# A change to a kernel

A Trainium2 kernel in raw Bass. Each change is traced through the code before it is run; then its result is given, and at the end why.

## The inputs

From the reference program:

~~~python
D_MODEL = 2048
BATCH = 1
SEQ = 256
DEPTH = 2
GRID_W = 64
CTX_LEN = 256
N_MIXERS = 2
N_HEADS = 16
N_KV_HEADS = 4
HEAD_DIM = D_MODEL // N_HEADS
KV_GROUP = N_HEADS // N_KV_HEADS
KV_DIM = N_KV_HEADS * HEAD_DIM
QKV_DIM = D_MODEL + 2 * KV_DIM
ROPE_THETA = 10000.0
Q_BLOCK = 128
N_FOURIER_GROUPS = 8
FOURIER_GROUP_DIM = D_MODEL // N_FOURIER_GROUPS
D_FF = 4 * D_MODEL
N_MOD = 6
EPS = 1e-6
N_ATTN_LAYERS = (DEPTH + N_MIXERS - 1) // N_MIXERS
N_FOURIER_LAYERS = DEPTH // N_MIXERS
kernel_name = "hybrid_gqa_fourier_dit_block"
_drawn_inputs = setup_inputs
def setup_inputs(seed: int = 0) -> dict:
    key = jax.random.key(seed)
    ks = jax.random.split(key, 16)
    f32 = jnp.float32
    def normal(k, shape, std):
        return jax.random.normal(k, shape, f32) * std
    return {
        "x": normal(ks[0], (BATCH, SEQ, D_MODEL), 1.0),
        "c": normal(ks[1], (BATCH, D_MODEL), 1.0),
        "ctx": normal(ks[2], (BATCH, CTX_LEN, D_MODEL), 1.0),
        "c_ctx": normal(ks[3], (D_MODEL,), 1.0),
        "ada_w": normal(ks[4], (DEPTH, D_MODEL, N_MOD * D_MODEL), 0.02),
        "ada_b": normal(ks[5], (DEPTH, N_MOD * D_MODEL), 0.05),
        "norm_mix_g": 1.0 + normal(ks[6], (DEPTH, D_MODEL), 0.02),
        "norm_mlp_g": 1.0 + normal(ks[7], (DEPTH, D_MODEL), 0.02),
        "attn_w_qkv": normal(ks[8], (N_ATTN_LAYERS, D_MODEL, QKV_DIM), D_MODEL ** -0.5),
        "attn_q_norm_g": 1.0 + normal(ks[9], (N_ATTN_LAYERS, HEAD_DIM), 0.02),
        "attn_k_norm_g": 1.0 + normal(ks[10], (N_ATTN_LAYERS, HEAD_DIM), 0.02),
        "attn_w_o": normal(ks[11], (N_ATTN_LAYERS, D_MODEL, D_MODEL), D_MODEL ** -0.5),
        "fourier_w_o": normal(ks[12], (N_FOURIER_LAYERS, D_MODEL, D_MODEL), D_MODEL ** -0.5),
        "mlp_w1": normal(ks[13], (DEPTH, D_MODEL, D_FF), D_MODEL ** -0.5),
        "mlp_w2": normal(ks[14], (DEPTH, D_FF, D_MODEL), D_FF ** -0.5),
        "final_norm_g": 1.0 + normal(ks[15], (D_MODEL,), 0.02),
    }
def setup_inputs(seed=0):
    import zlib
    import numpy as np
    out = dict(_drawn_inputs(seed))
    spreads = {}
    factors = {'norm_mix_g': 8.0,
     'norm_mlp_g': 2.786,
     'attn_q_norm_g': 8.0,
     'attn_k_norm_g': 8.0,
     'final_norm_g': 2.774}
    for name, (base, spread) in spreads.items():
        noise = np.random.default_rng([zlib.crc32(name.encode()), seed]).standard_normal(out[name].shape)
        drawn = base * np.exp(spread * noise) if base else spread * noise
        out[name] = __import__('jax').numpy.asarray(drawn.astype(out[name].dtype))
    for name, factor in factors.items():
        out[name] = (out[name] * factor).astype(out[name].dtype)
    return out
~~~

## The kernel

This version passes the check below. Parts that the changes do not touch are left out, as marked.

~~~python
from contextlib import ExitStack
import numpy as np
import concourse.bass as bass
from concourse import mybir
F32 = mybir.dt.float32
F32R = mybir.dt.float32r
ALU = mybir.AluOpType
ACT = mybir.ActivationFunctionType
AX_X = mybir.AxisListType.X
P = 128
D = 2048
KT = D // P
T = 256
# ... lines 14 to 22 left out
RAW = 3
SPLIT = 4
LOOKAHEAD = 4
QKV = 48
P_WO = (24, 168)
P_UP = (40, 184)
P_DOWN = (104, 248)
# ... lines 30 to 33 left out
COLS = {3: 0, 5: 1, 7: 2, 8: 3}
LAID = {3: 6, 5: 7, 7: 8, 8: 9}
FOURIER_STEPS = (1, 3, 4, 6, 7, 11, 13, 15, 19, 21, 23)
UP_STEPS = {0: (3, 4, 5), 1: (9,)}
# ... lines 38 to 43 stand in the diff
    return {6 * t: (9, t) for t in range(KT)}
# ... lines 45 to 101 left out
BLOCKED = (0, 2)
# ... lines 103 to 107 left out
def ops_at(q):
    return tuple((j, 1) for j in range(8)) if q in BLOCKED else ((0, 2), (2, 2), (4, 2), (6, 1), (7, 1))
def ops_before(q):
    return sum(len(ops_at(p)) for p in range(q))
# ... lines 112 to 125 stand in the diff
    stack = ExitStack()
    base = [(nc.sbuf_base + 31) // 32 * 32]
    def place(name, shape, dt, at):
        return nc.alloc_sbuf_tensor_at(name, shape, dt, offset=at)
    def sb(name, shape, dt=F32):
        at = base[0]
        base[0] += (int(np.prod(shape[1:])) * 4 + 31) // 32 * 32
        return place(name, shape, dt, at)
    x_tm = sb("x_tm", [P, 2, D])
    hh_at = base[0]
    hh = sb("hh", [P, KT, 2, T], F32R)
    xT = place("xT", [P, KT, 2, T], F32, hh_at)[:, :, 1, :]
    h_hi, h_lo = hh[:, :, 0, :], hh[:, :, 1, :]
    shared = base[0]
# ... lines 140 to 151 left out
    mod_col = sb("mod_col", [P, 192])
# ... lines 153 to 158 left out
    ss = sb("ss", [P, 10])
    rstd = sb("rstd", [P, 2, 2])
    ss_in = sb("ss_in", [P, 16])
    rst_in = sb("rst_in", [P, 4, 2])
# ... lines 163 to 168 stand in the diff
            return ada_raw[:, slot, :] if slot < 2 else g_row[:, :]
        return spare[slot - 3][:, :]
# ... lines 171 to 193 left out
    probT = place("probT", [P, 2, 4, T], F32, shared + 24576)
    prob = place("prob", [P, 3, 2 * T], F32, shared + 32768)
    nmax = place("nmax", [P, 32, 4], F32, shared + 38912)
    sum_down = place("sum_down", [P, D], F32, shared + 36864)
# ... lines 198 to 208 stand in the diff
    later_lo = place("later_lo", [P, 2, NC], F32R, ada_raw_at + 8192)
    gated = place("gated", [P, 2, 1024], F32, shared)
    junk = place("junk", [P, 1024], F32, shared + 45056)
    late_row = place("late_row", [P, D], F32, shared + 8192)
# ... lines 213 to 216 left out
    ps = stack.enter_context(nc.psum_tensor("ps", [P, 8, 512], F32))
    def sem(name):
        return stack.enter_context(nc.semaphore(name))
# ... lines 220 to 264 left out
    row_ready = sem("row_ready")
# ... lines 266 to 269 left out
    slice_done = sem("slice_done")
    ada_used = sem("ada_used")
    mod_ready = sem("mod_ready")
# ... lines 273 to 277 left out
    a_ready = sem("a_ready")
# ... lines 279 to 282 left out
    dve_step = sem("dve_step")
# ... lines 284 to 294 left out
    x_blk = sem("x_blk")
# ... lines 296 to 300 left out
    xT_ready = sem("xT_ready")
    hT_ready = sem("hT_ready")
    h16_ready = sem("h16_ready")
    h16_first = sem("h16_first")
    first_shaped = sem("first_shaped")
    hl_ready = sem("hl_ready")
    hl_first = sem("hl_first")
# ... lines 308 to 314 left out
    dft_hi_ready = sem("dft_hi_ready")
# ... lines 316 to 321 stand in the diff
    y_ready = sem("y_ready")
# ... lines 323 to 342 left out
    def w_slot(s):
        for l in range(2):
            i = s - 2 * P_DOWN[l] - 120
# ... lines 346 to 353 stand in the diff
        if q in BLOCKED:
            return j % 2, j // 2, WO_BANKS[j]
        return j // 4, j % 4, 4 * (1 - j // 4) + j % 4
    block = stack.enter_context(nc.Block())
    @block.sync
    def _(sp):
        def load_piece(piece, src):
            if piece >= RAW:
                sp.wait_ge(lo_ready, 2 * (piece - RAW) + 2)
            sp.dma_start(raw[:, piece % RAW, :, :], src).then_inc(raw_in[piece % RAW], 16)
        def load_columns(piece, src):
            if piece >= RAW:
                sp.wait_ge(lo_ready, 2 * (piece - RAW) + 2)
            dst = raw[:, piece % RAW, :, :].rearrange("p h (k n) -> p (h k) n", k=2)
            sp.dma_start(dst, src).then_inc(raw_in[piece % RAW], 16)
        def load_first(piece):
            if piece >= RAW:
                sp.wait_ge(lo_ready, 2 * (piece - RAW) + 2)
            sp.dma_start(raw[:, piece % RAW, :, :], wqkv_first[piece // 3, piece % 3]).then_inc(raw_in[piece % RAW], 16)
        def load_bias(v):
            lay, m = SUMS[v]
            for j in range(4):
                at = m * D + 512 * j
# ... lines 377 to 398 left out
        for b in range(4):
            for q in range(4):
                load_columns(P_WO[0] + 4 * b + q, wo_v[b, q])
                if (b, q) == (0, 3):
                    sp.wait_ge(head_sq_done, 48)
                    load_bias(0)
                if (b, q) == (1, 0):
                    sp.wait_ge(ada_mm, tensor_count(5))
                    spread_row(0, range(4))
        for l in range(2):
# ... lines 409 to 412 left out
            for b in range(16):
                for q in range(4):
                    load_columns(P_UP[l] + 4 * b + q, w1_v[l][b, q])
# ... lines 416 to 422 stand in the diff
        def store(tt, b):
            sp.dma_start(out[0, tt * P:(tt + 1) * P, 512 * b:512 * (b + 1)],
                         y_rows[:, tt, 512 * b:512 * (b + 1)]).then_inc(out_done, 16)
        for b in range(4):
            sp.wait_ge(fin_act, b + 1)
            store(0, b)
        for b in range(2):
            sp.wait_ge(fin_dve, b + 1)
            store(1, b)
            sp.wait_ge(fin_act, 5 + b)
            store(1, 2 + b)
        sp.wait_ge(out_done, 16 * 8)
    @block.gpsimd
    def _(pool):
        def load_start(n):
# ... lines 438 to 441 left out
            if n < 8:
                dst, src = ring(start_slot(n)).rearrange("p (k c) -> p k c", k=8), first_v[n // 4, n % 4 // 2, n % 2]
            else:
                dst, src = ring(start_slot(n)).rearrange("p (k c) -> p k c", k=4), start_v[n // 8, n % 8 // 4, n % 4]
# ... lines 446 to 499 left out
    def _(act):
        def split_hi(s):
            piece = s // 2
            act.wait_ge(raw_in[piece % RAW], 16 * (piece // RAW + 1))
            down = [s - 2 * first for first in P_DOWN if 120 <= s - 2 * first < 128]
            if down and down[0] >= 124:
                act.wait_ge(slice_done, s - 2 * SPLIT + 1 - QKV)
            elif down and down[0] < 122:
                act.wait_ge(slice_done, s - down[0] + 112 - QKV)
            elif down:
                act.wait_ge(ada_used, summed_before(8 * KT if s < 2 * P_UP[1] else 10 * KT))
            elif s >= QKV + SPLIT:
                act.wait_ge(slice_done, s - SPLIT + 1 - QKV)
            elif s >= SPLIT:
                act.wait_ge(prod_done, slot_used(s - SPLIT))
            act.activation(w_slot(s)[0], raw[:, piece % RAW, s % 2, :], ACT.Copy).then_inc(hi_ready, 1)
# ... lines 516 to 519 left out
        for tt in range(2):
# ... lines 521 to 670 left out
        def row_out(i, blocks, bank0):
            for b in blocks:
                act.wait_ge(row_T, row_full(i))
                act.activation(sum_of(i)[:, 512 * b:512 * (b + 1)], ps[:, bank0 + b, :], ACT.Copy).then_inc(row_ready, 1)
# ... lines 675 to 720 left out
        def square_banks(q, j, n):
            tt, nb, bank = bank_at(q, j)
            op, base = ops_at(q).index((j, n)), ops_before(q)
            act.wait_ge(x_blk, 8 * q + j + n)
            if q in BLOCKED:
                if base + op >= 2:
                    act.wait_ge(sq_done, base + max(op - 1, 0))
                part, at = nb, 512 * (op % 2)
            else:
                act.wait_ge(sq_done, base + min(op, 3))
                part, at = op - 2 * tt, 512 * (j % 2) if n == 1 else 0
            if q and part == 0:
                act.wait_ge(root_ready, 2 * (q - 1) + tt + 1)
            act.activation(junk[:, at:at + 512 * n], x_tm[:, tt, 512 * nb:512 * (nb + n)], ACT.Square, scale=D ** -0.5,
                           accum_out=ss[:, 5 * tt + 1 + part:5 * tt + 2 + part]).then_inc(sq_done, 1)
        def root_of(q, tt):
            count, n = ((7, 4), (8, 4))[tt] if q in BLOCKED else ((2, 2), (5, 3))[tt]
            act.wait_ge(sq_done, ops_before(q) + count)
            act.wait_ge(ss_ready, 2 * q + tt + 1)
# ... lines 740 to 750 stand in the diff
                    if k == 0:
                        continue
                    act.wait_ge(first_shaped, q // 2 + 1)
                act.activation(hT[:, i % 4, k, :], ps[:, bank, k * T:(k + 1) * T], ACT.Identity, bias=shift[:, kt:kt + 1],
                               scale=a_col[:, q + 2, kt:kt + 1]).then_inc(hT_ready, 1)
        def scaled(tt, blocks):
            act.wait_ge(inverted, tt + 3)
# ... lines 758 to 774 stand in the diff
                root_of(q, 0)
            if next_first:
                split_hi(next_first)
# ... lines 778 to 780 left out
            if q == 2:
                act.wait_ge(rows_T, LAID[8] - 5)
                act.activation(ada_rows[:, :], ps[:, 2, :], ACT.Copy).then_inc(rows_copied, 1)
            square_banks(q, 7, 1)
            root_of(q, 1)
            if q in BLOCKED:
# ... lines 787 to 816 stand in the diff
                    split_hi(60 + i)
                    if i in (2, 3, 10, 11, 18, 19):
# ... lines 819 to 827 left out
            shift = mod_col[:, 96 * l + 48:96 * l + 64]
# ... lines 829 to 861 left out
            def u_hi(i):
# ... lines 863 to 866 left out
                slot = 2 * (i % 8)
# ... lines 868 to 877 left out
            for s in range(124):
# ... lines 879 to 882 left out
                split_hi(first + s + LOOKAHEAD)
                if l == 0 and s == 88:
                    act.wait_ge(ulo_ready, 18)
# ... lines 886 to 892 stand in the diff
                if l == 1 and s == 80:
# ... lines 894 to 897 left out
    def _(dve):
        def split_lo(s):
            dve.wait_ge(hi_ready, s + 1)
            hi, lo = w_slot(s)
            nc.vector.tensor_tensor(lo, raw[:, s // 2 % RAW, s % 2, :], hi.bitcast(F32), ALU.subtract).then_inc(lo_ready, 1)
        def ada_step(v, t):
            i = KT * v + t
            n = summed_before(i)
            slot = vector_slot(i)
            dve.wait_ge(ada_in[slot], 16 * vector_count(i))
            if t == 0:
                before = {4: 3, 5: 4, 6: 5}.get(v)
                if v == 3:
                    dve.wait_ge(ada_mm, folded(2))
                if before in GATES:
                    dve.wait_ge(gate_T, GATES[before] + 1)
                if before in ROWS:
                    dve.wait_ge(row_T, row_full(before))
                if before in LAID:
                    dve.wait_ge(rows_T, LAID[before] - 5)
                elif before in COLS:
                    dve.wait_ge(col_T, COLS[before] + 1)
                if v == 7:
                    dve.wait_ge(ulo_ready, 22)
            if n > 0:
                dve.wait_ge(ada_used, n)
            col = silu[:, t, 0:1]
            if t == 0:
                ins = nc.vector.tensor_scalar(sum_of(v)[:, :], ring(slot), col, None, ALU.mult)
            else:
                ins = nc.vector.scalar_tensor_tensor(sum_of(v)[:, :], ring(slot), col, sum_of(v)[:, :],
                                                     ALU.mult, ALU.add)
            ins.then_inc(ada_used, 1)
# ... lines 931 to 958 left out
        def step(ins):
            ins.then_inc(dve_step, 1)
            steps[0] += 1
            dve.wait_ge(dve_step, steps[0])
# ... lines 963 to 968 left out
        for tt in range(2):
# ... lines 970 to 1087 left out
        for i, (dst, w) in enumerate(((bias_col[:, 0:96], 96), (bias_col[:, 96:192], 96), (misc[:, 32:96], 64))):
# ... lines 1089 to 1209 left out
        def gate_banks(q, j, n):
            tt, nb, bank = bank_at(q, j)
            cols = slice(512 * nb, 512 * (nb + n))
# ... lines 1213 to 1221 left out
            if j == 0:
                if q == 2:
                    dve.wait_ge(row_ready, row_full(6))
# ... lines 1225 to 1227 left out
            nc.vector.tensor_tensor(buf.rearrange("p (a t) -> p a t", a=n), ps[:, bank:bank + n, :],
                                    (ada_sum if q == 2 else g_row)[:, cols].rearrange("p (a t) -> p a t", a=n), ALU.mult).then_inc(gated_ready, 1)
            dve.wait_ge(gated_ready, ops_before(q) + op + 1)
            nc.vector.tensor_tensor(x_tm[:, tt, cols], x_tm[:, tt, cols], buf, ALU.add).then_inc(x_blk, n)
        def total(q, tt):
            count, n = ((6, 4), (6, 4))[tt] if q in BLOCKED else ((1, 2), (4, 3))[tt]
            dve.wait_ge(sq_done, ops_before(q) + count)
            nc.vector.tensor_reduce(rstd[:, tt, 0:1], ss[:, 5 * tt:5 * tt + n], AX_X, ALU.add).then_inc(ss_ready, 1)
        def invert(q, tt):
            dve.wait_ge(root_ready, 2 * q + tt + 1)
            ins = nc.vector.reciprocal(rstd[:, tt, 1:2], rstd[:, tt, 1:2])
# ... lines 1239 to 1251 stand in the diff
            nc.vector.tensor_tensor(h_lo[:, 2 * i:2 * i + 2, :], hT[:, i % 4], h_hi[:, 2 * i:2 * i + 2, :].bitcast(F32),
# ... lines 1253 to 1259 stand in the diff
            for k in range(2):
                if k == 0:
                    dve.wait_ge(first_shaped, q // 2 + 1)
# ... lines 1263 to 1271 stand in the diff
                total(q, 1)
# ... lines 1273 to 1287 left out
                weigh(0, 0, 2)
# ... lines 1289 to 1299 stand in the diff
            else:
# ... lines 1301 to 1306 left out
            if q == 3:
# ... lines 1308 to 1315 stand in the diff
                    cols = slice(512 * b, 512 * (b + 1))
                    nc.vector.tensor_scalar(y_rows[:, 1, cols], y_rows[:, 1, cols], rstd[:, 1, 1:2], None,
                                            ALU.mult).then_inc(fin_dve, 1)
        def weigh(tt, b, n):
            cols = slice(512 * b, 512 * (b + n))
            if (tt, b) == (0, 0):
                dve.wait_ge(fin_in, 16)
            dve.wait_ge(x_blk, 8 * 3 + 4 * tt + b + n)
# ... lines 1324 to 1349 stand in the diff
                for i in range(20):
                    split_lo(60 + i)
# ... lines 1352 to 1387 left out
            sums = step_slices(l)
# ... lines 1389 to 1405 left out
            def u_lo(i):
                slot = 2 * (i % 8)
                dve.wait_ge(uhi_ready, 32 * l + i + 1)
                nc.vector.tensor_tensor(h_lo[:, slot:slot + 2, :], u[:, 2 * i:2 * i + 2, :],
                                        h_hi[:, slot:slot + 2, :].bitcast(F32), ALU.subtract).then_inc(ulo_ready, 1)
# ... lines 1411 to 1417 left out
            for s in range(124):
                if s % 4 == 0 and s // 4 + 3 < 32:
                    u_lo(s // 4 + 3)
# ... lines 1421 to 1427 stand in the diff
                if l == 0 and s == 60:
# ... lines 1429 to 1433 left out
    def _(pe):
        mm = nc.tensor.matmul
        def three(dst, w_h, w_l, m_h, m_l, start, stop):
            mm(dst, w_h, m_h, start=start, stop=False, skip_group_check=True)
            mm(dst, w_h, m_l, start=False, stop=False, skip_group_check=True)
            return mm(dst, w_l, m_h, start=False, stop=stop, skip_group_check=True)
        def tile_out(bank0, j):
            return ps[:, bank0 + j // 2, (j % 2) * T:(j % 2 + 1) * T]
        def product(r):
# ... lines 1443 to 1450 left out
            hi, lo = (h_hi, h_lo) if tt < 2 else (hc_hi, hc_lo)
            pe.wait_ge(h_ready, 2 * c + 1 + tt // 2)
            tok = slice((tt % 2) * P, (tt % 2 + 1) * P)
            kts = group_tiles(c)
# ... lines 1455 to 1575 left out
        def turn_row(v, blocks, bank0):
            pe.wait_ge(biased, ROWS[v] + 1)
            for b in blocks:
                mm(ps[:, bank0 + b, :], ones[:, :], sum_of(v)[:, 512 * b:512 * (b + 1)], start=True, stop=True).then_inc(row_T, 1)
        def bank_of(tt, nb):
            return ps[:, 4 * (1 - tt) + nb, :]
        def rows_bank(s, k, tt, nb, start, stop, frees=0):
            tok, cols = slice(tt * P, (tt + 1) * P), slice(512 * (nb % 2), 512 * (nb % 2 + 1))
            hi, lo = w_slot(s)
# ... lines 1585 to 1596 left out
        def rows_first(l, first):
            pe.wait_ge(ulo_ready, 32 * l + 1)
            pe.wait_ge(ab_ready, 16 * l + 15)
            for tt in (1, 0):
                if tt == 0:
                    pe.wait_ge(ab_ready, 16 * l + 16)
                for half in range(2):
# ... lines 1604 to 1607 left out
                    if tt == 0:
                        ins.then_inc(slice_done, 1)
        def rows_last(first, tt, nb):
            for k in range(FT - 4, FT):
                s = first + 2 * k + nb // 2
                pe.wait_ge(lo_ready, s + 1)
# ... lines 1614 to 1620 stand in the diff
            for k in range(2):
                f = 2 * i + k
                ins = nc.tensor.transpose(ps[:, bank, k * T + tt * P:k * T + (tt + 1) * P], xn[:, tt, f * P:(f + 1) * P], ident[:, :])
            if tt == 1:
                ins.then_inc(xT_ready, 1)
        def up_slice(l, blk, p):
            s = 2 * P_UP[l] + 8 * blk + p
            pe.wait_ge(lo_ready, s + 1)
# ... lines 1629 to 1635 stand in the diff
                    both = ps[:, bank, :].rearrange("p (a t) -> p a t", a=2)
                    if k and j % 2:
                        mm(ps[:, bank, 0:T], w_lo[:, s % SPLIT, w], h_hi[:, k, :], start=False, stop=False, skip_group_check=True)
# ... lines 1639 to 1643 left out
            ins.then_inc(slice_done, 1)
# ... lines 1645 to 1738 left out
        for n in range(38):
# ... lines 1740 to 1790 left out
            if n in HEADS_AT:
                pe.wait_ge(head_T_out, 6 + HEADS_AT.index(n))
                if n >= 5:
                    pe.wait_ge(o_ready, (n - 3) // 2)
                turn_heads(6 + HEADS_AT.index(n), 7)
# ... lines 1796 to 1851 stand in the diff
                    for k in range(KT):
# ... lines 1853 to 1855 left out
                            early_piece(29 + k // 2)
# ... lines 1857 to 1868 stand in the diff
            def turn_pair(i):
                if i >= 4:
                    pe.wait_ge(hT_ready, hT_count(q, i - 4))
                for tt in range(2):
                    turn_x(q, tt, i, 4 + i % 4)
# ... lines 1874 to 1877 left out
            pe.wait_ge(x_blk, 8 * q + 6)
# ... lines 1879 to 1888 left out
            else:
                pe.wait_ge(mod_ready, COLS[8] + 1)
            pe.wait_ge(x_blk, 8 * q + 8)
            for blk in range(16):
                if blk == 1:
                    pe.wait_ge(hT_ready, hT_count(q, 7))
# ... lines 1895 to 1899 left out
                for p in range(8):
                    if blk == 0:
# ... lines 1902 to 1908 stand in the diff
                        pe.wait_ge(ab_ready, 16 * l + blk)
# ... lines 1910 to 1916 left out
                if l == 0 and blk in (5, 15):
                    pe.wait_ge(mod_ready, COLS[(3, 5)[blk // 15]] + 1)
# ... lines 1919 to 1926 left out
            for tt in range(2):
                for nb in range(4):
                    rows_last(first, tt, nb)
                    if l == 0 and tt == 1 and nb == 0:
                        pe.wait_ge(x_blk, 8 + 4)
# ... lines 1932 to 1934 left out
    stack.close()
def constants():
# ... lines 1937 to 1951 stand in the diff
def kernel(**inputs):
    import numpy as _np
# ... lines 1954 to 1958 left out
    for name in _INS:
# ... lines 1960 to 1966 stand in the diff
    for name, a in zip(("ident", "rope", "dft"), constants()):
        arrays[f"const_{name}"] = a
        args.append(nc.dram_tensor(f"const_{name}", a.shape, _mybir.dt.from_np(a.dtype), kind="ExternalInput").ap())
# ... lines 1970 to 1973 stand in the diff
~~~

## The check

Each version is built for the chip and then run in the instruction-level simulator with its race detector on. The run must end, and the outputs must be finite and agree with the reference within bounds. A version can fail by a data race, a semaphore race, a deadlock, NaN or inf, wrong values, a read of memory that it has not written, or a refusal by the build. The simulator fills memory that was never written with NaN and refuses most reads of bytes that still belong to an earlier tile.

## Change 1, to the kernel above

~~~diff
--- before.py
+++ after.py
@@ -38,6 +38,8 @@
 ADA_AFTER = ((-3, -2, -1, 1, 3, 5, 7, 9), (1, 2, 4, 5, 7, 8, 10, 11), (1, 2, 4, 5, 7, 8, 10, 11))
 ADA_BANK = (6, 7, 6, 7)
 FIRST_ON_VECTOR = (2, 5, 8, 11, 14)
+LINE_BANK = (4, 6, 2, 6)
+MIX_BANK = (0, 4, 2, 6)
 def step_slices(l):
     if l == 0:
         return {(0, 43, 84)[j] + ((12, 12, 11)[j] * t) // 5: (v, t) for j, v in enumerate(UP_STEPS[0]) for t in range(KT)}
@@ -112,14 +114,15 @@
 def full_before(q):
     return sum(4 if p in BLOCKED else 7 for p in range(q))
 def norm_count(q, tt, b):
-    return (0, 7, 15)[q] + 4 * tt + b + 1 - (q in BLOCKED and tt == 1 and b > 1)
+    return 7 * (q // 2) + 4 * tt + b + 1 - (tt == 1 and b > 1)
 def hT_count(q, i):
-    return 16 * q + 2 * i + 2 - (q // 2 + 1 if q in BLOCKED else 1)
+    return 16 * (q // 2) + 2 * i + 2 - (q // 2 + 1)
 def row_count(v, b):
     return 4 * ROWS[v] + b + 1
 def row_full(v):
     return row_count(v, 3)
 V_C, V_CC, V_MIX, V_MLP = 0, 16, 32, 64
+TOKENS = np.concatenate([np.arange(P), np.arange(T - 1, P - 1, -1)])
 N_MISC = 96
 def layer_block(nc, x, c, ctx_in, c_ctx, ada_w, ada_b, norm_mix_g, norm_mlp_g, w_qkv, q_g, k_g, w_o,
                 fourier_w, w1, w2, final_g, ident_in, rope_in, dft_in, out):
@@ -163,6 +166,7 @@
     q_rs = sb("q_rs", [P, HEADS, 2])
     a_col = sb("a_col", [P, 6, KT])
     eps_col = sb("eps_col", [P, 2])
+    ends_of = sb("ends_of", [P, 2, 4, 2])
     assert base[0] <= nc.sbuf_usable_end, base[0]
     def ring(slot):
         if slot < 3:
@@ -198,11 +202,13 @@
     def sum_of(v):
         return {7: sum_down, 8: g_row}.get(v, ada_sum)
     u = place("u", [P, FT, T], F32, shared)
-    z_hi = place("z_hi", [P, 2, 2, 2, P + 2], F32R, shared)
-    z_lo = place("z_lo", [P, 2, 2, 2, P + 2], F32R, shared + 8192)
-    dft = place("dft", [P, 2, 3 * T], F32, shared + 16384)
-    dft_hi = place("dft_hi", [P, 2, 3 * T], F32R, shared + 22528)
-    dft_lo = place("dft_lo", [P, 2, 3 * T], F32R, shared + 28672)
+    z_hi = place("z_hi", [P, 2, 4, 2, P + 2], F32R, shared + 35072)
+    z_lo = place("z_lo", [P, 2, 4, 2, P + 2], F32R, shared + 8192)
+    dft = place("dft", [P, 2, 3 * T], F32, shared + 16640)
+    dft_hi = place("dft_hi", [P, 2, 3 * T], F32R, shared + 22784)
+    dft_lo = place("dft_lo", [P, 2, 3 * T], F32R, shared + 28928)
+    x0 = place("x0", [P, 2, D], F32R, shared + 49152)
+    x1 = place("x1", [P, 4, 2, 512], F32R, hh_at + 16384)
     late_hi = place("late_hi", [P, 2, NC], F32R, hh_at)
     late_lo = place("late_lo", [P, 2, NC], F32R, hh_at + 8192)
     later_hi = place("later_hi", [P, 2, NC], F32R, ada_raw_at)
@@ -316,6 +322,12 @@
     dft_ready = sem("dft_ready")
     z_mm = sem("z_mm")
     zhi_ready = sem("zhi_ready")
+    z_padded = sem("z_padded")
+    xs_hi = sem("xs_hi")
+    xs_lo = sem("xs_lo")
+    token_scale = sem("token_scale")
+    pos_hi = sem("pos_hi")
+    pos_lo = sem("pos_lo")
     z_ready = sem("z_ready")
     y_mm = sem("y_mm")
     yhi_ready = sem("yhi_ready")
@@ -346,8 +358,24 @@
             if 0 <= i < SPLIT:
                 return late_hi[:, i, :] if i < 2 else later_hi[:, i - 2, :], late_lo[:, i, :] if i < 2 else later_lo[:, i - 2, :]
         return w_hi[:, s % SPLIT, :], w_lo[:, s % SPLIT, :]
-    def z_bank(g, nt):
-        return ps[:, 2 * (g % 2) + nt, 0:2 * P + 4].rearrange("p (a n) -> p a n", a=2)
+    def split_part(n):
+        if n < 2:
+            cols = slice(1024 * n, 1024 * (n + 1))
+            return x_tm[:, 0, cols], x0[:, 0, cols], x0[:, 1, cols]
+        if n == 2:
+            return x_tm[:, 1, 0:1024].rearrange("p (b c) -> p b c", b=2), x1[:, 0:2, 0, :], x1[:, 0:2, 1, :]
+        return x_tm[:, 1, 512 * (n - 1):512 * n], x1[:, n - 1, 0, :], x1[:, n - 1, 1, :]
+    def lines_of(kt):
+        return ps[:, LINE_BANK[kt // 4] + kt % 4 // 2, (kt % 2) * T:(kt % 2 + 1) * T]
+    def lines_split(kt):
+        return lines_of(kt).rearrange("p (h n) -> p h n", h=2)[:, :, 1:P]
+    def mixed(q):
+        return ps[:, MIX_BANK[q]:MIX_BANK[q] + 2, :].rearrange("p a (g n) -> p a g n", g=2)
+    def y_moves(q, part):
+        src = mixed(q)
+        dst = part[:, 4 * q:4 * q + 4, :].rearrange("p (g a) t -> p a g t", a=2)
+        return ((dst[:, :, :, 0:P], src[:, :, :, 0:P]), (dst[:, 0, :, P:T], src[:, 1, :, 1:P + 1]),
+                (dst[:, 1, :, P:T], src[:, 0, :, 1:P + 1]), (dst[0:1, :, :, P:T], src[0:1, :, :, 1:P + 1]))
     def turned_bank(m):
         return 3 if m >= 5 and m % 2 else 6
     def bank_at(q, j):
@@ -416,7 +444,7 @@
                     if b == (12, 15)[l] and q % 2:
                         spread_row((4, 9)[l], (q - 1, q))
                 if b == 5:
-                    sp.wait_ge(xT_ready, 16 * l + 8)
+                    sp.wait_ge(xT_ready, 8 * l + 8)
                     load_bias((4, 9)[l])
             for k in range(FT):
                 load_piece(P_DOWN[l] + k, w2_v[l][k])
@@ -740,11 +768,11 @@
             act.activation(rstd[:, tt, 1:2], ss[:, 5 * tt + n:5 * tt + n + 1], ACT.Sqrt,
                            bias=rstd[:, tt, 0:1]).then_inc(root_ready, 1)
         def modulate(q, i, bank, shift, gained):
-            act.wait_ge(xT_ready, 8 * q + i + 1)
+            act.wait_ge(xT_ready, 4 * q + i + 1)
             if i == 0:
                 act.wait_ge(a_ready, gained)
-            if 8 * q + i >= 4:
-                act.wait_ge(hl_ready, 8 * q + i - 3)
+            if 4 * q + i >= 4:
+                act.wait_ge(hl_ready, 4 * q + i - 3)
             for k in range(2):
                 kt = 2 * i + k
                 if i == 0 and q in BLOCKED:
@@ -758,17 +786,46 @@
             for b in blocks:
                 cols = slice(512 * b, 512 * (b + 1))
                 act.activation(y_rows[:, tt, cols], y_rows[:, tt, cols], ACT.Copy, scale=rstd[:, tt, 1:2]).then_inc(fin_act, 1)
+        def raise_x(n):
+            src, hi, _ = split_part(n)
+            act.wait_ge(x_blk, 8 + (2, 4, 6, 7, 8)[n])
+            if n >= 2:
+                act.wait_ge(slice_done, 2 * P_DOWN[0] - QKV + (120 if n == 2 else 128))
+            act.activation(hi, src, ACT.Copy).then_inc(xs_hi, 1)
+        def scale_lines(tt):
+            act.wait_ge(token_scale, tt + 1)
+            act.activation(dft_hi[:, tt, 0:T], dft[:, tt, 0:T], ACT.Copy, scale=rstd[:, tt, 1:2]).then_inc(pos_hi, 1)
+        def raise_z(q):
+            if q >= 2:
+                act.wait_ge(y_mm, q - 1)
+            for i in range(4):
+                kt = 4 * q + i
+                if i % 2 == 0:
+                    act.wait_ge(z_mm, 2 * q + i // 2 + 1)
+                act.activation(z_hi[:, q % 2, i, :, 1:P], lines_split(kt), ACT.Copy, scale=a_col[:, 3, kt:kt + 1]).then_inc(zhi_ready, 1)
+        def raise_y(q):
+            act.wait_ge(y_mm, q + 1)
+            for n, (dst, src) in enumerate(y_moves(q, h_hi)):
+                if n == 3:
+                    act.wait_ge(yhi_ready, 4 * q + 3)
+                act.activation(dst, src, ACT.Copy).then_inc(yhi_ready, 1)
         def stage_end(q, next_first):
             if q not in BLOCKED:
                 square_banks(q, 0, 2)
+                if q == 1:
+                    raise_x(0)
                 square_banks(q, 2, 2)
                 root_of(q, 0)
                 if q == 1:
+                    raise_x(1)
+                    scale_lines(0)
                     act.wait_ge(rows_T, LAID[7] - 5)
                     act.activation(ada_rows[:, :], ps[:, 7, :], ACT.Copy).then_inc(rows_copied, 1)
                 if q == 3:
                     scaled(0, range(4))
                 square_banks(q, 4, 2)
+                if q == 1:
+                    raise_x(2)
                 square_banks(q, 6, 1)
             else:
                 square_banks(q, 6, 1)
@@ -787,30 +844,27 @@
                 act.wait_ge(inverted, q // 2 + 1)
                 act.activation(xn[:, 1, 512:1024], x_tm[:, 1, 512:1024], ACT.Copy, scale=rstd[:, 1, 1:2]).then_inc(xn_act, 1)
             if q == 1:
-                row_out(6, range(2), 0)
+                scale_lines(1)
+                raise_x(3)
+                raise_x(4)
+                row_out(6, range(4), 0)
             if q == 3:
                 scaled(1, range(2, 4))
         for l in range(2):
             if l == 1:
-                shift = mod_col[:, 96:112]
-                for i in range(2):
-                    modulate(1, i, 6 + i % 2, shift, 12)
-                row_out(6, range(2, 4), 2)
-                for g in range(9):
-                    if g < 8:
-                        for nt in range(2):
-                            act.wait_ge(z_mm, 2 * g + nt + 1)
-                            if g >= 2:
-                                act.wait_ge(y_mm, g - 1)
-                            act.activation(z_hi[:, g % 2, nt], z_bank(g, nt), ACT.Copy).then_inc(zhi_ready, 1)
-                    if g + 2 < 8:
-                        modulate(1, g + 2, 6 + g % 2, shift, 12)
-                    if g >= 1:
-                        act.wait_ge(y_mm, g)
-                        act.activation(h_hi[:, 2 * g - 2:2 * g, :], ps[:, 4 + (g - 1) % 2, :].rearrange("p (a t) -> p a t", a=2),
-                                       ACT.Copy, scale=1.0 / T).then_inc(yhi_ready, 1)
-                    if 2 <= g < 6:
-                        split_hi(2 * P_WO[1] + g - 2)
+                first = 2 * P_WO[1]
+                raise_z(0)
+                raise_z(1)
+                split_hi(first)
+                split_hi(first + 1)
+                raise_z(2)
+                raise_y(0)
+                raise_z(3)
+                raise_y(1)
+                split_hi(first + 2)
+                split_hi(first + 3)
+                raise_y(2)
+                raise_y(3)
             first = 2 * P_WO[l]
             if l == 0:
                 for i in range(20):
@@ -886,7 +940,7 @@
                     act.dma_start(dft[:, :, :], dft_in.rearrange("(k p) n -> p k n", p=P)).then_inc(dft_in_sem, 16)
                 if l == 0 and s == 104:
                     act.wait_ge(dft_in_sem, 16)
-                    act.activation(dft_hi[:, :, :], dft[:, :, :], ACT.Copy).then_inc(dft_hi_ready, 1)
+                    act.activation(dft_hi[:, :, T:3 * T], dft[:, :, T:3 * T], ACT.Copy).then_inc(dft_hi_ready, 1)
                 if l == 0 and s == 44:
                     act.wait_ge(ulo_ready, 8)
                     act.dma_start(late_row[0:1, :], ada_b[1:2, 2 * D:3 * D]).then_inc(bias_in, 16)
@@ -1239,13 +1293,16 @@
             if q == 3 or q in BLOCKED and tt == 1:
                 ins.then_inc(inverted, 1)
                 dve.wait_ge(inverted, q // 2 + 1 if q in BLOCKED else tt + 3)
+            elif q == 1:
+                ins.then_inc(token_scale, 1)
+                dve.wait_ge(token_scale, tt + 1)
             else:
                 step(ins)
         def normed(q, tt, b):
             cols = slice(512 * b, 512 * (b + 1))
             nc.vector.tensor_scalar(xn[:, tt, cols], x_tm[:, tt, cols], rstd[:, tt, 1:2], None, ALU.mult).then_inc(xn_ready, 1)
         def h_split(q, i):
-            c0 = 8 * q + i
+            c0 = 4 * q + i
             dve.wait_ge(hT_ready, hT_count(q, i))
             nc.vector.tensor_copy(h_hi[:, 2 * i:2 * i + 2, :], hT[:, i % 4]).then_inc(h16_ready, 1)
             dve.wait_ge(h16_ready, c0 + 1)
@@ -1253,7 +1310,7 @@
                                     ALU.subtract).then_inc(hl_ready, 1)
         def first_tile(q):
             shift = mod_col[:, 48 * q + 48:48 * q + 64]
-            dve.wait_ge(xT_ready, 8 * q + 1)
+            dve.wait_ge(xT_ready, 4 * q + 1)
             dve.wait_ge(a_ready, 11 + q)
             nc.vector.tensor_scalar(hT[:, 0, 0, :], ps[:, 4, 0:T], a_col[:, q + 2, 0:1], shift[:, 0:1], ALU.mult,
                                     ALU.add).then_inc(first_shaped, 1)
@@ -1263,9 +1320,40 @@
                 else:
                     dve.wait_ge(hT_ready, hT_count(q, 0))
                 nc.vector.tensor_copy(h_hi[:, k, :], hT[:, 0, k, :]).then_inc((h16_first, h16_ready)[k], 1)
-                dve.wait_ge((h16_first, h16_ready)[k], (q // 2 + 1, 8 * q + 1)[k])
+                dve.wait_ge((h16_first, h16_ready)[k], (q // 2 + 1, 4 * q + 1)[k])
                 nc.vector.tensor_tensor(h_lo[:, k, :], hT[:, 0, k, :], h_hi[:, k, :].bitcast(F32),
                                         ALU.subtract).then_inc((hl_first, hl_ready)[k], 1)
+        def lower_x(n):
+            src, hi, lo = split_part(n)
+            dve.wait_ge(xs_hi, n + 1)
+            nc.vector.tensor_tensor(lo, src, hi.bitcast(F32), ALU.subtract).then_inc(xs_lo, 1)
+        def lower_lines(tt):
+            dve.wait_ge(pos_hi, tt + 1)
+            nc.vector.scalar_tensor_tensor(dft_lo[:, tt, 0:T], dft[:, tt, 0:T], rstd[:, tt, 1:2], dft_hi[:, tt, 0:T].bitcast(F32),
+                                           ALU.mult, ALU.subtract).then_inc(pos_lo, 1)
+        def lower_z(q):
+            if q >= 2:
+                dve.wait_ge(y_mm, q - 1)
+            slot, kts, ends = q % 2, slice(4 * q, 4 * q + 4), ends_of[:, q % 2]
+            for i in range(4):
+                kt = 4 * q + i
+                dve.wait_ge(zhi_ready, 4 * q + i // 2 * 2 + 2)
+                nc.vector.scalar_tensor_tensor(z_lo[:, slot, i, :, 1:P], lines_split(kt), a_col[:, 3, kt:kt + 1],
+                                               z_hi[:, slot, i, :, 1:P].bitcast(F32), ALU.mult, ALU.subtract).then_inc(z_ready, 1)
+            sums = ps[:, LINE_BANK[q]:LINE_BANK[q] + 2, :].rearrange("p b (i h n) -> p (b i) h n", i=2, h=2)[:, :, :, 0]
+            ends_hi, ends_lo = (z[:, slot].rearrange("p i h n -> p i (h n)")[:, :, 0:2 * P:P] for z in (z_hi, z_lo))
+            step(nc.vector.tensor_tensor(ends[:, :, :], sums, a_col[:, 3, kts].unsqueeze(2).to_broadcast([P, 4, 2]), ALU.mult))
+            step(nc.vector.scalar_tensor_tensor(ends[:, :, 0], mod_col[:, 96 + 4 * q:100 + 4 * q], float(T), ends[:, :, 0], ALU.mult,
+                                                ALU.add))
+            step(nc.vector.tensor_copy(ends_hi, ends[:, :, :]))
+            nc.vector.tensor_tensor(ends_lo, ends[:, :, :], ends_hi.bitcast(F32), ALU.subtract).then_inc(z_ready, 1)
+        def lower_y(q):
+            for n, ((dst, src), (hi, _)) in enumerate(zip(y_moves(q, h_lo), y_moves(q, h_hi))):
+                if n == 0:
+                    dve.wait_ge(yhi_ready, 4 * q + 4)
+                if n == 3:
+                    dve.wait_ge(y_ready, 4 * q + 3)
+                nc.vector.tensor_tensor(dst, src, hi.bitcast(F32), ALU.subtract).then_inc(y_ready, 1)
         def stage_end(q, next_first, middle=None):
             if q in BLOCKED:
                 total(q, 0)
@@ -1289,11 +1377,13 @@
             gate_banks(q, 2, 2)
             if q == 3:
                 weigh(0, 2, 2)
+            else:
+                lower_x(0)
             total(q, 0)
             invert(q, 0)
             if q == 1:
-                for b in range(4):
-                    normed(q, 0, b)
+                lower_lines(0)
+                lower_x(1)
             gate_banks(q, 4, 2)
             if q == 3:
                 weigh(1, 0, 2)
@@ -1308,8 +1398,10 @@
                 weigh(1, 3, 1)
             invert(q, 1)
             if q == 1:
-                for b in range(4):
-                    normed(q, 1, b)
+                lower_lines(1)
+                lower_x(2)
+                lower_x(3)
+                lower_x(4)
             else:
                 dve.wait_ge(weighted, 5)
                 for b in range(2):
@@ -1324,26 +1416,25 @@
             nc.vector.tensor_tensor(y_rows[:, tt, cols], x_tm[:, tt, cols], late_row[:, cols], ALU.mult).then_inc(weighted, 1)
         for l in range(2):
             if l == 1:
-                h_split(1, 0)
-                h_split(1, 1)
-                for g in range(9):
-                    if g < 8:
-                        for nt in range(2):
-                            dve.wait_ge(zhi_ready, 2 * g + nt + 1)
-                            nc.vector.tensor_tensor(z_lo[:, g % 2, nt], z_bank(g, nt), z_hi[:, g % 2, nt].bitcast(F32),
-                                                    ALU.subtract).then_inc(z_ready, 1)
-                    if g + 2 < 8:
-                        h_split(1, g + 2)
-                    if g >= 1:
-                        dve.wait_ge(yhi_ready, g)
-                        nc.vector.scalar_tensor_tensor(h_lo[:, 2 * g - 2:2 * g, :],
-                                                       ps[:, 4 + (g - 1) % 2, :].rearrange("p (a t) -> p a t", a=2), 1.0 / T,
-                                                       h_hi[:, 2 * g - 2:2 * g, :].bitcast(F32),
-                                                       ALU.mult, ALU.subtract).then_inc(y_ready, 1)
-                    if 2 <= g < 6:
-                        split_lo(2 * P_WO[1] + g - 2)
-                    if g in (1, 6, 7):
-                        ada_step(8, (1, 6, 7).index(g))
+                first = 2 * P_WO[1]
+                for z in (z_hi, z_lo):
+                    nc.vector.memset(z[:, :, :, :, :].rearrange("p s i h n -> p (s i) (h n)")[:, :, P + 1:P + 3].bitcast(F32), 0.0).then_inc(z_padded, 1)
+                dve.wait_ge(a_ready, 12)
+                lower_z(0)
+                lower_z(1)
+                split_lo(first)
+                split_lo(first + 1)
+                ada_step(8, 0)
+                lower_z(2)
+                lower_y(0)
+                lower_z(3)
+                lower_y(1)
+                split_lo(first + 2)
+                split_lo(first + 3)
+                ada_step(8, 1)
+                lower_y(2)
+                lower_y(3)
+                ada_step(8, 2)
             first = 2 * P_WO[l]
             v = 8
             if l == 0:
@@ -1421,7 +1512,7 @@
                 split_lo(first + s + LOOKAHEAD)
                 if l == 0 and s == 104:
                     dve.wait_ge(dft_hi_ready, 1)
-                    nc.vector.tensor_tensor(dft_lo[:, :, :], dft[:, :, :], dft_hi[:, :, :].bitcast(F32),
+                    nc.vector.tensor_tensor(dft_lo[:, :, T:3 * T], dft[:, :, T:3 * T], dft_hi[:, :, T:3 * T].bitcast(F32),
                                             ALU.subtract).then_inc(dft_ready, 1)
                 if l == 0 and s % 3 == 2 and s // 3 < KT:
                     ada_step(6, s // 3)
@@ -1614,7 +1705,7 @@
                 ins = rows_bank(s, k, tt, nb, False, k == FT - 1, 4 if tt == 1 and nb == 2 and k == FT - 4 else 0)
             ins.then_inc(*((slice_done, 4) if tt == 1 and nb == 3 else (bank_full, 1)))
         def turn_x(q, tt, i, bank, wait_bank=None):
-            if q in BLOCKED and tt == 1 and i // 2 == 1:
+            if tt == 1 and i // 2 == 1:
                 pe.wait_ge(xn_act, q // 2 + 1)
             else:
                 pe.wait_ge(xn_ready, norm_count(q, tt, i // 2))
@@ -1629,7 +1720,7 @@
             for a in range(2):
                 k = 2 * p + a
                 if blk == 0 and p == 0:
-                    pe.wait_ge((hl_first, hl_ready)[a], (l + 1, 16 * l + 1)[a])
+                    pe.wait_ge((hl_first, hl_ready)[a], (l + 1, 8 * l + 1)[a])
                 for j in range(4):
                     bank = 4 * (blk % 2) + j
                     w = slice(512 * a + P * j, 512 * a + P * (j + 1))
@@ -1796,56 +1887,51 @@
         for l in range(2):
             q = 2 * l
             if l == 1:
-                def half_dft(part, k):
-                    return part[:, k, 0:2 * T].rearrange("p (a n) -> p a n", a=2)[:, :, 0:P + 2]
-                def channels(z, g, nt, cs, ct):
-                    return z[:, g % 2, nt, cs, ct:ct + P]
-                def stage1(g):
-                    pe.wait_ge(hl_ready, 8 + g + 1)
-                    if g >= 2:
-                        pe.wait_ge(z_ready, 2 * g - 2)
-                    for nt in range(2):
-                        tok = slice(nt * P, (nt + 1) * P)
-                        for k in range(2):
-                            ins = three(z_bank(g, nt), h_hi[:, 2 * g + k, tok], h_lo[:, 2 * g + k, tok], half_dft(dft_hi, k),
-                                        half_dft(dft_lo, k), k == 0, k == 1)
-                        ins.then_inc(z_mm, 1)
-                def stage2(g):
-                    pe.wait_ge(z_ready, 2 * g + 2)
-                    if g == 0:
-                        pe.wait_ge(row_ready, row_full(6))
-                    if g >= 2:
-                        pe.wait_ge(y_ready, g - 1)
-                    for ct in range(2):
-                        for cs in range(2):
-                            for nt in range(2):
-                                r0 = (0, 2 * T)[cs] if ct == 0 else cs * T
-                                ins = three(ps[:, 4 + g % 2, ct * T:(ct + 1) * T], channels(z_hi, g, nt, cs, ct),
-                                            channels(z_lo, g, nt, cs, ct), dft_hi[:, nt, r0:r0 + T], dft_lo[:, nt, r0:r0 + T],
-                                            ct == 0 and cs == 0 and nt == 0, cs == 1 and nt == 1)
+                def token_part(tt, part, kt):
+                    if tt == 0:
+                        return x0[:, part, kt * P:(kt + 1) * P]
+                    return x1[:, kt // 4, part, (kt % 4) * P:(kt % 4 + 1) * P]
+                def along_tokens(q, tt):
+                    pe.wait_ge(pos_lo, tt + 1)
+                    pe.wait_ge(xs_lo, (q // 2 + 1, (3, 3, 4, 5)[q])[tt])
+                    for i in range(4):
+                        kt = 4 * q + i
+                        ins = three(lines_of(kt), token_part(tt, 0, kt), token_part(tt, 1, kt), dft_hi[:, tt, 0:T], dft_lo[:, tt, 0:T],
+                                    tt == 0 and i % 2 == 0, tt == 1)
+                        if tt == 1 and i % 2:
+                            ins.then_inc(z_mm, 1)
+                def along_channels(q):
+                    pe.wait_ge(z_ready, 5 * q + 5)
+                    lines_hi, lines_lo = (z[:, q % 2].rearrange("p (g k) h n -> p g k (h n)", k=2) for z in (z_hi, z_lo))
+                    for a in range(2):
+                        for part in range(2):
+                            at = T + P * (2 * a + part)
+                            cols, to = ((slice(0, P + 2), slice(0, P + 2)), (slice(P + 2, T + 2), slice(0, P)))[part]
+                            for k in range(2):
+                                ins = three(mixed(q)[:, a, :, to], dft_hi[:, k, at:at + P], dft_lo[:, k, at:at + P],
+                                            lines_hi[:, :, k, cols], lines_lo[:, :, k, cols], part == 0 and k == 0, part == 1 and k == 1)
                     ins.then_inc(y_mm, 1)
-                def turn_pair(i):
-                    if i >= 2:
-                        pe.wait_ge(hT_ready, hT_count(1, i - 2))
-                    for tt in range(2):
-                        turn_x(1, tt, i, 6 + i % 2)
+                pe.wait_ge(x_blk, 8 + 4)
+                along_tokens(0, 0)
+                pe.wait_ge(mod_ready, COLS[7] + 1)
+                along_tokens(1, 0)
                 pe.wait_ge(x_blk, 8 + 6)
                 turn_row(6, range(2), 0)
-                turn_row(6, range(2, 4), 2)
-                pe.wait_ge(mod_ready, COLS[7] + 1)
-                for tt in range(2):
-                    for i in range(2):
-                        turn_x(1, tt, i, 6 + i)
-                pe.wait_ge(row_ready, row_count(6, 1))
+                pe.wait_ge(x_blk, 8 + 8)
+                turn_row(6, range(2, 4), 0)
+                along_tokens(0, 1)
+                along_tokens(1, 1)
+                pe.wait_ge(row_ready, row_full(6))
+                along_tokens(2, 0)
+                along_tokens(2, 1)
                 pe.wait_ge(dft_ready, 1)
-                pe.wait_ge(x_blk, 8 + 8)
-                stage1(0)
-                for g in range(8):
-                    if g + 2 < 8:
-                        turn_pair(g + 2)
-                    if g + 1 < 8:
-                        stage1(g + 1)
-                    stage2(g)
+                pe.wait_ge(z_padded, 2)
+                along_channels(0)
+                pe.wait_ge(z_ready, 10)
+                along_tokens(3, 0)
+                along_tokens(3, 1)
+                for i in range(1, 4):
+                    along_channels(i)
             if l == 0:
                 pe.wait_ge(exp_ready, 32)
                 for b in (1, 2):
@@ -1857,12 +1943,10 @@
                 pe.wait_ge(x_blk, 2)
                 block_last(0)
             else:
-                first = 2 * P_WO[l]
-                pe.wait_ge(z_ready, 16)
-                pe.wait_ge(y_ready, 8)
-                pe.wait_ge(hT_ready, hT_count(1, 7))
                 for b in range(3):
                     for k in range(KT):
+                        if b == 0 and k % 4 == 0:
+                            pe.wait_ge(y_ready, k + 4)
                         for tt in range(2):
                             block_unit(2, 2 * b + tt, k)
                 block_last(2)
@@ -1902,7 +1986,7 @@
                         if 2 <= p < 6:
                             turn_pair(p + 2)
                         if p:
-                            pe.wait_ge(hl_ready, 8 * q + p + 1)
+                            pe.wait_ge(hl_ready, 4 * q + p + 1)
                     up_slice(l, blk, p)
                     t = turns(l).get(8 * blk + p)
                     if t is not None:
@@ -1937,15 +2021,18 @@
     ident = np.eye(P, dtype=np.float32)
     n_freq = HD // 4
     inv = (np.float32(10000.0) ** (-np.arange(n_freq, dtype=np.float32) / np.float32(n_freq))).astype(np.float32)
-    tok = np.arange(T)
+    tok = TOKENS
     row, col = (tok // GRID_W).astype(np.float32), (tok % GRID_W).astype(np.float32)
     ang = np.concatenate([row[:, None] * inv, col[:, None] * inv], axis=1)
     ang = np.repeat(ang, 2, axis=1).astype(np.float64)
     sign = np.where(np.arange(HD) % 2, 1.0, -1.0)[None, :]
     rope = np.stack([np.cos(ang), sign * np.sin(ang)]).astype(np.float32)
-    k = np.outer(np.arange(T), np.arange(T)) % T
-    th = 2.0 * np.pi * k / T
-    dft = np.concatenate([np.cos(th), np.sin(th), -np.sin(th)], axis=1).astype(np.float32)
+    turn = 2.0 * np.pi / T
+    along = np.concatenate([np.cos(turn * (np.outer(tok, np.arange(P + 1)) % T)), np.sin(turn * (np.outer(tok, np.arange(1, P)) % T))], axis=1)
+    lower = np.arange(P)
+    upper = np.concatenate([[P], T - np.arange(1, P)])
+    across = [f(turn * (np.outer(np.arange(T), ch) % T)) * (s / T) for ch in (lower, upper) for f, s in ((np.cos, 1.0), (np.sin, -1.0))]
+    dft = np.concatenate([along, *across], axis=1).astype(np.float32)
     return ident, rope, dft
 _INS = ["x", "c", "ctx", "c_ctx", "ada_w", "ada_b", "norm_mix_g", "norm_mlp_g", "attn_w_qkv", "attn_q_norm_g",
         "attn_k_norm_g", "attn_w_o", "fourier_w_o", "mlp_w1", "mlp_w2", "final_norm_g"]
@@ -1960,7 +2047,9 @@
         a = inputs[name]
         if name == "fourier_w_o":
             a = a.reshape(1, D // T, 2, P, D)
-            a = _np.stack([a[:, :, 0], a[:, :, 1, ::-1]], axis=2).reshape(1, D, D)
+            a = _np.stack([a[:, :, 0], _np.roll(a[:, :, 1, ::-1], 1, axis=2)], axis=2).reshape(1, D, D)
+        if name == "x":
+            a = a[:, TOKENS]
         a = _np.ascontiguousarray(a)
         arrays[f"in_{name}"] = a
         args.append(nc.dram_tensor(f"in_{name}", a.shape, _mybir.dt.from_np(a.dtype), kind="ExternalInput").ap())
@@ -1970,4 +2059,4 @@
     args.append(nc.dram_tensor("out_0", (1, T, D), _mybir.dt.float32, kind="ExternalOutput").ap())
     layer_block(nc, *args)
     r = _run(nc, [arrays], core_ids=[0])
-    return r.results[0]["out_0"]
+    return r.results[0]["out_0"][:, TOKENS]
~~~

### Trace

1. Hunks in order.
- Tables: adds LINE_BANK, MIX_BANK, TOKENS; recounts norm_count and hT_count.
- Buffers: ends_of (64 B); z_hi/z_lo become [P,2,4,2,130]; dft* move by 256 B; x0 and x1 are new.
- Semaphores: z_padded, xs_hi, xs_lo, token_scale, pos_hi, pos_lo.
- Helpers: split_part, lines_of, lines_split, mixed, y_moves.
- SP: xT_ready wait becomes 8l+8.
- ACT: modulate recounted; raise_x, scale_lines, raise_z, raise_y added; the Fourier loop is replaced; dft_hi split covers T:3T.
- DVE: lower_x, lower_lines, lower_z, lower_y; pad memsets; dft_lo covers T:3T.
- PE: along_tokens, along_channels; block 2 waits y_ready per four tiles.
- Host: dft table, rope positions, fourier_w_o rows, x and output permuted.

2. Bytes past `shared`. z_lo is 2*4*2*130*4 = 8320: 8192..16512. dft 16640..22784, dft_hi ..28928, dft_lo ..35072, z_hi 35072..43392, junk 45056..49152, x0 49152..65536, the end of u (64*256*4 = 65536). gated ends at 8192. Only sum_down (36864..45056) and late_row (8192..16384) overlap z; both are earlier users. ends_of is small; the space total cannot be formed.

3. Does dft land on live u? The 88-step wait `ulo_ready, 18` frees 18*2048 = 36864 bytes, past dft_lo's 35072. That is the wait guarding the load, so it covers it. By s=104 DVE has issued u_lo(29).

4. x0 covers u tiles 48..63. `raise_x(0)` waits x_blk 10, which follows accumulation with u_lo(31) consumed. Free by then.

5. x1 covers h tiles 8..15. raise_x(2) writes blocks 0,1, tiles 8..11, whose last u pairs are 28,29, slices 112..119. Its wait 2*104-48+120 = 280 counts exactly those. raise_x(3),(4) write tiles 12..15, pairs 30,31, slices 120..127, and wait 288, reached by `(slice_done, 4)` at tt=1, nb=3. The late weights lie in tiles 0..7, untouched until raise_y(0), after y_mm.

6. sum_down under z_hi: the pad memset is DVE work after stage_end(1); raise_z waits z_mm, which PE raises after `mod_ready, COLS[7] + 1`. The column work for v=7 is left out, but those readers precede that count.

7. PSUM. Stage q=1 has tt=0 in banks 4..7 and tt=1 in 0..3. x_blk 12 frees 4..7, so lines 0 take 4,5. Lines 1 take 6,7 after mod_ready (ACT's ada_rows copy of bank 7 is before it). turn_row uses 0,1 after x_blk 14 and 2,3 after 16. Lines 2 take 2,3 and mixed(0) takes 0,1 after row_full(6). Lines 3 take 6,7 after z_ready 10, five per q, so lower_z(1) is finished. mixed(1) in 4,5, mixed(2) in 2,3, mixed(3) in 6,7 each follow their own lines' z_ready.

8. Accumulation flags. Two tiles share a bank; only the first of them (i=0 or i=2) at tt=0 starts. The Trainium skill's PSUM page says a start clears the bits of the whole bank and a later matmul overwrites clear bits, so i=1 overwrites its columns first and tt=1 adds. In mixed, part 0 writes 130 columns per g, part 1 adds onto 0..127 without start. No second start clears a live group.

9. Do ACT and DVE meet in a bank? lower_z waits 4q+2 for i=0,1 and 4q+4 for i=2,3: ACT has left the bank. lower_y waits yhi_ready 4q+4, all four moves. z slots: q=2 waits y_mm 1, q=3 waits y_mm 2, on both engines.

10. Uninitialised cells. lines_split fills flat 1..127 and 131..257; ends fill `0:2 * P:P`, which is 0 and 128; memset fills 129,130. Matmuls read 0..129 and 130..257. Complete; z_padded 2 is awaited. Cells 258,259 are never read.

11. Values. h = x*r[n]*a[c] + shift[c]; the token sum of shift is T at frequency 0 only, which is `float(T)` on ends[:, :, 0]. Lines hold cos 0..128 and sin 1..127. Channel tables are cos and -sin, scaled 1/256. Upper channels are 128,255..129. Token position 128+m is 255-m, frequency m+1 mirrored, equal to the opposite channel at m+1: moves 1 and 2. Channels 0 and 128 mirror to themselves: move 3 on partition 0, after `yhi_ready, 4 * q + 3`. The weight rows, reversed then rolled by one, give 255..128 -> 128,255..129. TOKENS is its own inverse (TOKENS[255-m] = 128+m), so the output indexing restores order. Rope uses TOKENS for x; whether ctx also reads that rope table is left out.

12. Counters. hT: layer 0 gives 15, hT_count(2,0) = 16. xn_ready: 7 then 8. modulate(2,0) waits hl_ready 5, the last user of slot 0. first_tile waits xT_ready 9; up_slice 8l+1 = 9. All consistent.

13. Removed waits: ACT's `a_ready, 12` before scaling goes, while raise_z reads a_col[:, 3]. Can it read early? z_mm 1 needs xs_lo 3, from lower_x(2), late in DVE's stage_end(1). DVE itself waits a_ready 12 right after. The a_col producer is in left-out lines; if in stage_end before lower_x(2), the strict FIFO of VectorE and the PE chain order it. This is the thinnest link.

14. Hang? DVE lower_lines(0) needs pos_hi 1; ACT gets there after root_of and token_scale 1, given by invert. lower_x(0) needs only raise_x(0). xs_lo thresholds 1,1,2,2 and 3,3,4,5 match split_part. Trips: raise_z(2) needs y_mm 1, which needs z_ready 5; raise_z(3) needs y_mm 2 and z_mm 7, PE having passed z_ready 10; along_channels(2),(3) need 15 and 20. split_hi(336) waits slice_done 285, met by 288. No cycle.

15. Block 2 formerly waited for all y; now k=0 starts after y_ready 4, while mixed(1..3) in banks 2..7 may be unread. It is safe only if WO_BANKS[0] and WO_BANKS[1] are banks 0 and 1, freed by lower_y(0). WO_BANKS is left out. At k=4,8,12 it waits 8,12,16, matching the tiles.

16. Legality: DVE ops take one PSUM input each (lower_z, ends, lower_y); the matmul outputs are 2x130 within a bank; partition-0 moves start at 0. The memset goes through an F32 view; the Trainium skill does not say anything against it.

17. Weighing: nothing printed fails. The riskiest new access is block 2's early start beside mixed(1..3), closed by `pe.wait_ge(y_ready, k + 4)` given banks 0,1; next is a_col without its own wait. The forecast is a pass, with those as the residual risk.

Verdict before the run: it passes the check (chance of passing: 73 in 100).

### Result

The version passed the check. It also gave the right result on a Trainium2 chip.

## Why change 1 passed

A near version failed with a data race:

~~~text
PsumBankConflict: PSUM bank conflict (core 0): DVE READ(ps) and the earlier Activation READ(ps) both use PSUM bank 4, partitions 0-31, and nothing orders them: the earlier instruction is Activation instruction #709 and engine DVE is only synchronized with Activation instructions through #703.
Prior Instruction I-3051 : ACT Activation out=[dt.float32r@z_hi_108_set+261:[[2080, 128], [130, 2], [1, 127]]] in=[dt.float32@ps_set+2305:[[4096, 128], [128, 2], [1, 127]], 0, dt.float32@a_col_73_set+49:[[96, 128], [1, 1]], 0] func=ActivationFunctionType.Copy  update:S[zhi_ready]++1
[cut]
~~~

From that version to this one (the hunks that bear on the fault; 2 others are left out):

~~~diff
--- before.py
+++ after.py
@@ -1335,6 +1335,10 @@
             if q >= 2:
                 dve.wait_ge(y_mm, q - 1)
-            dve.wait_ge(z_mm, 2 * q + 2)
-            slot, kts = q % 2, slice(4 * q, 4 * q + 4)
+            slot, kts, ends = q % 2, slice(4 * q, 4 * q + 4), ends_of[:, q % 2]
+            for i in range(4):
+                kt = 4 * q + i
+                dve.wait_ge(zhi_ready, 4 * q + i // 2 * 2 + 2)
+                nc.vector.scalar_tensor_tensor(z_lo[:, slot, i, :, 1:P], lines_split(kt), a_col[:, 3, kt:kt + 1],
+                                               z_hi[:, slot, i, :, 1:P].bitcast(F32), ALU.mult, ALU.subtract).then_inc(z_ready, 1)
             sums = ps[:, LINE_BANK[q]:LINE_BANK[q] + 2, :].rearrange("p b (i h n) -> p (b i) h n", i=2, h=2)[:, :, :, 0]
             ends_hi, ends_lo = (z[:, slot].rearrange("p i h n -> p i (h n)")[:, :, 0:2 * P:P] for z in (z_hi, z_lo))
@@ -1344,12 +1348,8 @@
             step(nc.vector.tensor_copy(ends_hi, ends[:, :, :]))
             nc.vector.tensor_tensor(ends_lo, ends[:, :, :], ends_hi.bitcast(F32), ALU.subtract).then_inc(z_ready, 1)
-            for i in range(4):
-                kt = 4 * q + i
-                dve.wait_ge(zhi_ready, kt + 1)
-                nc.vector.scalar_tensor_tensor(z_lo[:, slot, i, :, 1:P], lines_split(kt), a_col[:, 3, kt:kt + 1],
-                                               z_hi[:, slot, i, :, 1:P].bitcast(F32), ALU.mult, ALU.subtract).then_inc(z_ready, 1)
         def lower_y(q):
             for n, ((dst, src), (hi, _)) in enumerate(zip(y_moves(q, h_lo), y_moves(q, h_hi))):
-                dve.wait_ge(yhi_ready, 4 * q + (4 if n else 1))
+                if n == 0:
+                    dve.wait_ge(yhi_ready, 4 * q + 4)
                 if n == 3:
                     dve.wait_ge(y_ready, 4 * q + 3)
~~~

The easiest place to break is the handover of a PSUM bank from ACT to DVE. `raise_z` and `lower_z` read the same line banks, and `raise_y` and `lower_y` the same mixed banks.

The Trainium skill's PSUM page makes two engines in one bank and quadrant at once a collision, two reads included. The message applies the same rule.

Here `dve.wait_ge(zhi_ready, 4 * q + i // 2 * 2 + 2)` holds DVE off a bank until both ACT tiles of it are done. For q=0 that is 2 for bank 4 and 4 for bank 5. The `sums` read comes after that loop, so it inherits 4q+4. `lower_y` waits for 4q+4 before its first move.

The near version read `sums` after only `dve.wait_ge(z_mm, 2 * q + 2)`, which orders PE and not ACT. The named ACT instruction reads ps+2305, which is bank 4, tile 1, with a_col+49, so it belongs to `raise_z(0)`. DVE was synchronized only through #703, so the other party is likely the `sums` read of `lower_z(0)`; the message cuts off the DVE instruction.

Its `zhi_ready, kt + 1` also admitted DVE to bank 4 after tile 0 alone, and `yhi_ready` 4q+1 did the same for the mixed banks. Neither was reported.

The trace in hindsight. The forecast was right. Step 9 decided it: its thresholds 4q+2 and 4q+4, and 4q+4 for `lower_y`, are the ones that keep the banks apart, though it does not mention the `sums` read.

Step 2 is false in "Only sum_down (36864..45056) and late_row (8192..16384) overlap z": `prob` (32768..38912), `nmax` (38912..39424), `probT` (from 24576) and `u` (0..65536) are printed too, and all but `probT` demonstrably overlap z_hi at 35072..43392.

Steps 6, 13 and 15 rested on left-out lines: the v=7 column work, the producer of `a_ready` 12, and `WO_BANKS`. The pass shows that no race was reported there and the values agreed.

To carry over. When ACT and DVE both read PSUM tiles packed two to a bank, check that every read by the second engine, small strided ones included, waits for the first engine's last access to that whole bank and not only for the matmul.
